# A change to a kernel

A Trainium2 kernel in Tile. Each change is traced through the code before it is run; then its result is given, and at the end why.

## The inputs

From the reference program:

~~~python
D_MODEL = 1024
BATCH = 1
SEQ = 256
DEPTH = 2
D_FF = 2816
N_EVEN = (DEPTH + 1) // 2
N_ODD = DEPTH // 2
N_ADA = 9
EPS = 1e-6
NEG_INF = -1e30
Q_BLOCK = 128
CONV_WIDTH = 512
CONV_GROUPS = 8
CONV_TAPS = 3
MLA_HEADS = 8
MLA_NOPE = 64
MLA_ROPE = 32
MLA_V = 64
Q_LORA = 256
KV_LORA = 128
ROPE_THETA = 10000.0
HY_IN = 3 * CONV_WIDTH + Q_LORA + KV_LORA + MLA_ROPE
HY_MIX = CONV_WIDTH + MLA_HEADS * MLA_V
NSA_HEADS = 16
NSA_KV_HEADS = 2
NSA_GROUP = NSA_HEADS // NSA_KV_HEADS
NSA_DK = 64
CMP_BLOCK = 32
CMP_STRIDE = 16
CMP_HID = 128
SLC_BLOCK = 64
N_SEL = 8
WINDOW = 512
FORCE_SCORE = 1e4
NSA_KV_W = 2 * NSA_KV_HEADS * NSA_DK
NSA_IN = NSA_HEADS * NSA_DK + 3 * NSA_KV_W + 3 * NSA_HEADS
HEAD_DIM = 64
MEM_DIM = D_MODEL // 4
MEM_HEADS = MEM_DIM // HEAD_DIM
MEM_LEN = 256
FOX_DIM = D_MODEL - MEM_DIM
FOX_HEADS = FOX_DIM // HEAD_DIM
CONV_DIM = D_MODEL - MEM_DIM
CONV_WIDTH_2 = 31
D_FF_2 = ((8 * D_MODEL // 3 + 127) // 128) * 128
N_EXPERTS = 8
TOP_K = 2
DEPTH_3 = 1
def setup_inputs(seed=0):
    out = dict(first_inputs(seed))
    for name, value in second_inputs(seed + 1).items():
        if name != "x":
            out[name + "_2"] = value
    for name, value in third_inputs(seed + 2).items():
        if name != "x":
            out[name + "_3"] = value
    return out
def setup_inputs(seed=0):
    import zlib
    import numpy as np
    out = dict(_drawn_inputs(seed))
    spreads = {}
    factors = {'hy_q_norm': 7.921,
     'hy_kv_norm': 8.0,
     'nsa_cmp_pe': 3.291,
     'nsa_gate_b': 6.179,
     'norm_mix_2': 4.004,
     'norm_mem_2': 8.0,
     'g_mq_2': 8.0,
     'g_mk_2': 8.0,
     'fox_g_q_2': 5.473,
     'fox_g_k_2': 4.301,
     'conv_b_in_2': 5.188,
     'conv_ln_g_2': 2.843,
     'conv_ln_b_2': 3.45,
     'q_norm_g_3': 5.06,
     'k_norm_g_3': 4.608,
     'norm_xattn_g_3': 6.756,
     'norm_mem_g_3': 4.302,
     'xq_norm_g_3': 7.039,
     'xk_norm_g_3': 6.845,
     'conv_b_3': 36.603,
     'norm_ffn_g_3': 3.67}
    for name, (base, spread) in spreads.items():
        noise = np.random.default_rng([zlib.crc32(name.encode()), seed]).standard_normal(out[name].shape)
        drawn = base * np.exp(spread * noise) if base else spread * noise
        out[name] = __import__('jax').numpy.asarray(drawn.astype(out[name].dtype))
    for name, factor in factors.items():
        out[name] = (out[name] * factor).astype(out[name].dtype)
    return out
~~~

## The kernel

This version passes the check below. Parts that the changes do not touch are left out, as marked.

~~~python
import math
from contextlib import ExitStack
import numpy as np
import concourse.bass as bass
import concourse.tile as tile
from concourse import mybir
from concourse.bass import ds
from concourse.masks import make_identity
F32 = mybir.dt.float32
F32R = mybir.dt.float32r
BF = mybir.dt.bfloat16
I32 = mybir.dt.int32
# ... lines 13 to 18 left out
KD = D // P
# ... lines 20 to 26 left out
class Packed:
# ... lines 28 to 47 left out
    def fill(self, arrays):
# ... lines 49 to 63 left out
def column_table():
# ... lines 65 to 81 left out
        cols.append((n, 8, lambda a, n=n: chunked(a[n + "_3"][0])))
# ... lines 83 to 92 left out
    cols.append(("xq_norm_g", 2, lambda a: chunked(a["xq_norm_g_3"][0])))
# ... lines 94 to 132 left out
class Norm:
# ... lines 134 to 165 left out
    def turn(self, t, halves=(0, 1)):
        bd, nc = self.bd, self.bd.nc
        a, b = self.a, self.b
        sl = slice(t * P, (t + 1) * P)
        hs = []
        for i in halves:
            c0 = 4 * i
            p = bd.ps()
            for c in range(4):
                nc.tensor.transpose(p[:, c * P:(c + 1) * P], self.xn[t][:, (c0 + c) * P:(c0 + c + 1) * P], bd.ident)
            hv = bd.tmp().rearrange("p (c q) -> p c q", q=P)
            if b is None:
                nc.vector.tensor_tensor(hv, p.rearrange("p (c q) -> p c q", q=P),
                                        a[:, c0:c0 + 4, None].to_broadcast([P, 4, P]), op=OP.mult)
            else:
                for c in range(4):
                    k = c0 + c
                    if i:
                        nc.vector.tensor_scalar(hv[:, c], p[:, c * P:(c + 1) * P], a[:, k:k + 1], b[:, k:k + 1],
                                                op0=OP.mult, op1=OP.add)
                    else:
                        nc.scalar.activation(hv[:, c], p[:, c * P:(c + 1) * P], AF.Identity, scale=a[:, k:k + 1],
                                             bias=b[:, k:k + 1])
            hs.append((c0, hv))
        for c0, hv in hs:
            bd.store_split((self.dst[0][:, c0:c0 + 4, sl], self.dst[1][:, c0:c0 + 4, sl]), hv)
# ... lines 192 to 195 left out
class Router(Norm):
# ... lines 197 to 206 left out
    def turn(self, t):
        bd, nc = self.bd, self.bd.nc
        zt = []
        for c in range(0, KD, 4):
            p = bd.transposes(self.xn[t][:, c * P:], 4)
            z = bd.tmp().rearrange("p (c q) -> p c q", q=P)
            (nc.scalar.copy if c else nc.vector.tensor_copy)(z, p)
            zt += [z[:, k] for k in range(4)]
        lp = bd.ps()
        for k, z in enumerate(zt):
            bd.mm(lp[:, :8], z, self.wr[:, k], k == 0, k == KD - 1)
        lg, rank = self.lg[:, t], self.rank[:, t]
        nc.vector.tensor_copy(lg, lp[:, :8])
        a, b = (bd.tile(bd.rp, [P, 8, 8], n) for n in ("la", "lb"))
        mine, theirs = lg[:, :, None].to_broadcast([P, 8, 8]), lg[:, None, :].to_broadcast([P, 8, 8])
        nc.vector.tensor_tensor(b, theirs, mine, op=OP.is_equal)
        nc.vector.tensor_tensor(a, theirs, mine, op=OP.is_gt)
        nc.vector.tensor_tensor(b, b, self.lower, op=OP.mult)
        nc.vector.tensor_tensor(a, a, b, op=OP.add)
        nc.vector.tensor_reduce(rank, a, axis=AX.X, op=OP.add)
        nc.vector.tensor_scalar(self.mask[:, t], rank, 2.0, None, op0=OP.is_lt)
class Build:
    RAW, PART, SPLIT = 6, 1024, 4
    ON_DVE = (31, 31, 31, 4, 0, 0)
    def __init__(self, tc, pk, consts, out, stop=None, start=None, plan=None):
# ... lines 232 to 237 left out
        self.bg, self.pending, self.fill = [], [], []
# ... lines 239 to 260 left out
        return self.pp.tile([P, 512], F32, tag="ps", name=self.name("ps"))
# ... lines 262 to 298 left out
    def defer(self, f, wait=0):
        self.pending.append((f, wait))
    def run_pending(self, last=False):
        fs, self.pending = self.pending, []
        for f, wait in fs:
            if wait and not last:
                self.pending.append((f, wait - 1))
            else:
                f()
    def feed(self, n=1):
        for _ in range(min(n, len(self.fill))):
            self.fill.pop(0)()
    def drain(self):
        while self.fill:
# ... lines 313 to 382 left out
    def token_gemm(self, ps, xs, w, first, last):
        wh, wl = w
        for k, (a, b) in enumerate(xs):
# ... lines 386 to 388 left out
    def chunks(self, xs, k0=0, k1=None):
# ... lines 390 to 393 left out
    def gemm(self, xs, groups, skew=False, half=None):
        kc = len(xs)
        outs, tiles = [], []
        for key, idx, cols in groups:
            w = sum(c1 - c0 for c0, c1 in cols)
            step = min(kc, 2048 // w)
            ps = [self.ps()[:, :w] for _ in range(2)]
            outs.append(ps)
            for k0 in range(0, kc, step):
                tiles.append((ps, key, idx, k0, min(kc, k0 + step), cols))
        if skew:
            ws = [self.wtile(key, idx, k0, k1, cols) for _, key, idx, k0, k1, cols in tiles]
        for t in range(2 if skew else 1):
            for i, (ps, key, idx, k0, k1, cols) in enumerate(tiles):
                if skew and t == 0 and i == len(tiles) - 1:
                    self.run_pending()
                w = ws[i] if skew else self.wtile(key, idx, k0, k1, cols)
                for u in ([t] if skew else range(2)):
                    self.token_gemm(ps[u], self.of(xs, u, k0, k1), w, k0 == 0, k1 == kc)
                    self.feed()
                if i == len(tiles) - 1:
                    self.late += t == 1 or not skew
                elif not skew or t == 1:
                    self.free()
                if not skew and i == min(1, len(tiles) - 1):
                    self.run_pending()
            if half is not None:
                half(t, [ps[t] for ps in outs])
        return outs
    def channel_gemm(self, xs, key, idx, cols, outs):
        kc = len(xs)
        tiles = [(k0, k0 + 4, self.wtile(key, idx, k0, k0 + 4, cols)) for k0 in range(0, kc, 4)]
        for c, out in enumerate(outs):
# ... lines 427 to 433 left out
            if c == 0:
                self.run_pending()
            self.feed()
        self.late += len(tiles)
    def out_steps(self, xs, key, idx, norm=None, gate=None, held=3):
# ... lines 439 to 457 left out
        for i, (k0, k1) in enumerate(tiles[:-held]):
            w = self.wtile(key, idx, k0, k1, [(0, D)])
            for t in range(2):
                for n in range(2):
                    work(t, n, k0, k1, w)
                if i == 0 and t == 0:
                    self.run_pending()
# ... lines 465 to 468 left out
        for n in range(2):
            for i, (k0, k1) in enumerate(tiles[-held:]):
# ... lines 471 to 475 left out
            if n == 0:
                self.run_pending()
# ... lines 478 to 485 left out
        for n in range(2):
            for i, w in enumerate(ws):
                work(1, n, *w)
                if n:
                    if i == 0:
                        if norm is not None:
                            norm.turn(0)
# ... lines 493 to 495 left out
        if norm is not None:
            norm.scale(1)
            self.defer(lambda: norm.turn(1))
# ... lines 499 to 599 left out
    def add_rows(self, t, n, ps, gate=None):
# ... lines 601 to 606 left out
        nc.vector.tensor_tensor(x, ps, x, op=OP.add)
    def ffn(self, ka, ia, a0, kb, ib, b0, kd, idn, norm=None, gate=None):
        nc, tc = self.nc, self.tc
        xs = self.chunks(self.hT)
        with tc.tile_pool(name=self.name("ffn"), bufs=1) as pool:
            gs = self.pair(pool, [P, FF // P, S], "gT")
            def finish(t, pa, pb, n, c0):
# ... lines 614 to 617 left out
                self.defer(lambda: self.turn_split(g, n // P, t, gs, c0))
            for j in range(5):
                groups = [(k, i, [(o + 512 * j, o + 512 * j + 512)]) for k, i, o in ((ka, ia, a0), (kb, ib, b0))]
                pa, pb = self.gemm(xs, groups, j == 0)
                for t in range(2):
                    finish(t, pa[t], pb[t], 512, 4 * j)
            if ka == kb:
                pc, = self.gemm(xs, [(ka, ia, [(a0 + 2560, a0 + FF), (b0 + 2560, b0 + FF)])])
                pa, pb = [p[:, :256] for p in pc], [p[:, 256:] for p in pc]
            else:
                pa, pb = self.gemm(xs, [(k, i, [(o + 2560, o + FF)]) for k, i, o in ((ka, ia, a0), (kb, ib, b0))])
# ... lines 629 to 643 left out
    def attend(self, pool, jobs):
        for step in self.attend_steps(pool, jobs):
            if step == "end":
                self.drain()
            elif step == "more" or len(self.fill) > 2:
                self.feed()
    def attend_steps(self, pool, jobs):
# ... lines 651 to 661 left out
        def scores(u):
            nk, causal = u["nk"], u["job"]["causal"]
            s = u["s"] = self.ps()
            for i, (q, k, _) in enumerate(u["sub"]):
# ... lines 666 to 682 left out
        def turn(u, i):
            n = len(u["sub"]) * u["nk"] // P
            p = self.transposes(u["e"], n)
            et = self.tile(pool, [P, 512], "et", 3)
            u["et"] = et[:, :n * P].rearrange("p (c q) -> p c q", q=P)
            if i % 2:
                nc.scalar.copy(u["et"], p)
            else:
                nc.vector.tensor_copy(u["et"], p)
        def values(u):
# ... lines 693 to 695 left out
            for i, (_, _, v) in enumerate(u["sub"]):
# ... lines 697 to 708 left out
        for i in range(n + 4):
# ... lines 710 to 712 left out
            if 0 <= i - 2 < n:
                turn(units[i - 2], i)
# ... lines 715 to 730 left out
    def attend_out(self, pool, jobs, xs, key, idx, norm=None, gate=None):
# ... lines 732 to 743 left out
    def head_rstd(self, xs, n, d):
# ... lines 745 to 747 left out
        for i, x in enumerate(xs):
# ... lines 749 to 808 left out
    def memory_turns(self, n, gains):
        n.a, n.dst = self.col(gains), self.pair(self.hp, [P, KD, S], "hT")
        for t in range(2):
            for half in range(2):
                n.turn(t, (half,))
                yield
        yield
    def memory_gemms(self, hT, key, idx, groups, finish):
        xs = self.chunks(hT)
        for g, cols in groups:
            ps = [self.ps() for _ in range(2)]
            for b in range(2):
                w = self.wtile(key, idx, 4 * b, 4 * b + 4, [cols])
                for t in range(2):
                    self.token_gemm(ps[t], self.of(xs, t, 4 * b, 4 * b + 4), w, b == 0, b == 1)
                    if t == 0:
                        self.run_pending()
# ... lines 826 to 830 left out
    def memory_2(self, n):
        nc = self.nc
        for i in range(2):
            k = self.kept[i][:, :512]
            v = self.kept[i][:, 512:]
            def finish(_, ps, i=i, k=k, v=v):
# ... lines 837 to 841 left out
                def turn():
                    for t in range(2):
                        self.head_T(ys[t], 4, self.col(f"g_mk{i}"), kt.rearrange("p (j q) -> p j q", j=2), t)
                    nc.gpsimd.dma_start(k, kt)
                self.defer(turn, 1)
            yield from self.memory_turns(n, f"norm_mem{i}")
            yield from self.memory_gemms(n.dst, "w_mem_kv_2", i, [(0, (0, 512))], finish)
        self.run_pending(True)
    def memory_3(self, n):
        nc = self.nc
        def finish(g, ps):
            for t, y in enumerate(self.cross_norm(ps)):
                def turn(t=t, y=y):
                    k = self.tmp()
                    self.cross_T(y, "xk_norm_g", k.rearrange("p (c q) -> p c q", c=4), 0, 0)
                    d = self.kept3[:, g * D:(g + 1) * D].rearrange("p (c q) -> p c q", c=4)
                    nc.gpsimd.dma_start(d[:, :, t * P:(t + 1) * P], k.rearrange("p (c q) -> p c q", c=4))
                self.defer(turn, 1)
# ... lines 860 to 863 left out
        self.run_pending(True)
# ... lines 865 to 877 left out
    def refill(self, steps, n):
        self.fill += [lambda: next(steps, None)] * n
# ... lines 880 to 891 left out
    def head_norm(self, xs, n):
# ... lines 893 to 895 left out
        for k, x in enumerate(xs):
# ... lines 897 to 906 left out
    def cross_norm(self, xs):
        nc = self.nc
        r = self.head_rstd(xs, 2, 256)
        ys = []
        for k, x in enumerate(xs):
            y = self.tmp()
            for h in range(2):
                o, i, s = y[:, h * 256:(h + 1) * 256], x[:, h * 256:(h + 1) * 256], r[:, 2 * k + h:2 * k + h + 1]
                if h:
                    nc.scalar.activation(o, i, AF.Copy, scale=s)
                else:
                    nc.vector.tensor_scalar(o, i, s, None, op0=OP.mult)
            ys.append(y)
        return ys
    def cross_T(self, y, g, dst, c0, t):
        p = self.transposes(y, 4)
        d = dst[:, c0:c0 + 4, t * P:(t + 1) * P]
        if t:
            for c in range(4):
                self.nc.scalar.activation(d[:, c], p[:, c], AF.Copy, scale=self.col(g, c % 2))
        else:
            self.nc.vector.tensor_tensor(d.rearrange("p (h c) q -> p h c q", c=2), p.rearrange("p (h c) q -> p h c q", c=2),
                                         self.col(g, 0, 2)[:, None, :, None].to_broadcast([P, 2, 2, P]), op=OP.mult)
# ... lines 930 to 944 left out
    def hybrid(self, norm):
        tc, nc = self.tc, self.nc
        xs = self.chunks(self.hT)
        with ExitStack() as ctx:
            outer = ctx.enter_context(tc.tile_pool(name=self.name("hy"), bufs=1))
            conv = self.pair(outer, [P, 4, S], "conv")
            qT = self.tile(outer, [96, 8, S], "qT")
            kT = self.tile(outer, [96, 8, S], "kT")
            v = self.tile(outer, [P, 2, 8, 64], "v")
            with tc.tile_pool(name=self.name("hyi"), bufs=1) as pool:
                low, = self.gemm(xs, [("hy_w_in", 0, [(1536, 1952)])], True)
# ... lines 956 to 960 left out
                for t in range(2):
                    for j, c in enumerate(parts):
                        nc.scalar.activation(cn[t][:, c], low[t][:, c], AF.Square, accum_out=ms[:, 2 * j + t:2 * j + t + 1])
                for j, n in enumerate((256, 128)):
                    nc.vector.tensor_scalar(ms[:, 2 * j:2 * j + 2], ms[:, 2 * j:2 * j + 2], 1 / n, EPS, op0=OP.mult, op1=OP.add)
                r = self.rsqrt(self.small(4, tag="msr"), ms, 4)
                for t in range(2):
                    for j, c in enumerate(parts):
# ... lines 969 to 977 left out
                def turn():
                    for t in range(2):
                        p = self.transposes(cn[t], 3)
                        h = self.tmp()
                        for c in range(3):
                            g = self.col("hy_q_norm", c) if c < 2 else self.col("hy_kv_norm", 0)
                            nc.scalar.activation(h[:, c * P:(c + 1) * P], p[:, c], AF.Copy, scale=g)
                        sl = slice(t * P, (t + 1) * P)
                        self.store_split((cs[0][:, :, sl], cs[1][:, :, sl]),
                                         h[:, :384].rearrange("p (c q) -> p c q", q=P))
                self.defer(turn, 1)
# ... lines 989 to 1007 left out
                kp = self.gemm(ck, [("hy_w_ukv", 0, [(c, c + 512)]) for c in (0, 512)])
                for t in range(2):
# ... lines 1010 to 1015 left out
                    self.defer(lambda k=k, t=t: self.heads_T(kT, k, 8, 96, t), 1)
                qp = self.gemm(cq, [("hy_w_uq", 0, [(c, c + 384)]) for c in (0, 384)])
                for t in range(2):
# ... lines 1019 to 1022 left out
                    self.defer(lambda q=q, t=t: self.heads_T(qT, q, 8, 96, t), 1)
                conv_part(2)
                conv_part(3)
                self.run_pending(True)
            with tc.tile_pool(name=self.name("hya"), bufs=1) as pool:
                mix = self.pair(pool, [P, 4, S], "mix")
                jobs = []
                for t in range(2):
                    heads = [(qT[:, h, t * P:(t + 1) * P], kT[:, h], lambda b, h=h: v[:, b, h]) for h in range(8)]
# ... lines 1032 to 1036 left out
    def nsa(self, norm):
        tc, nc = self.tc, self.nc
        xs = self.chunks(self.hT)
        with ExitStack() as ctx:
            outer = ctx.enter_context(tc.tile_pool(name=self.name("ns"), bufs=1))
            qT = self.tile(outer, [P, 8, S], "qT")
# ... lines 1043 to 1048 left out
            with tc.tile_pool(name=self.name("nsi"), bufs=1) as pool:
# ... lines 1050 to 1052 left out
                for i, j in enumerate((0, 0, 1)):
# ... lines 1054 to 1057 left out
                pc, pk = self.gemm(xs, [("nsa_w_in", 0, [(1024, 1536)]), ("nsa_w_in", 0, [(1536, 1840)])], True)
                for t in range(2):
# ... lines 1060 to 1069 left out
                    def turn(t=t, kvc=kvc):
                        self.heads_T(kvT, kvc, 2, P, t)
                        p = self.ps()
                        for j in range(2):
                            nc.tensor.transpose(p[:, j * P:(j + 1) * P], kv[:, t, j * 256:j * 256 + P], self.ident)
                        nc.vector.tensor_copy(kT[:, :, t * P:(t + 1) * P], p[:, :256].rearrange("p (j q) -> p j q", q=P))
                    self.defer(turn)
                mem = self.memory_rows("mem_2")
                pq, = self.gemm(xs, [("nsa_w_in", 0, [(0, 512)])])
                qs = [self.tile(pool, [P, 8, 2, 64], "q", 2) for _ in range(2)]
                for t in range(2):
                    (nc.scalar.copy if t else nc.vector.tensor_copy)(qs[t][:, :, 0], pq[t].rearrange("p (r d) -> p r d", d=64))
# ... lines 1082 to 1092 left out
                pq, = self.gemm(xs, [("nsa_w_in", 0, [(512, 1024)])])
                self.drain()
                hs = next(steps)
                for t in range(2):
                    (nc.scalar.copy if t else nc.vector.tensor_copy)(qs[t][:, :, 1], pq[t].rearrange("p (r d) -> p r d", d=64))
                for t in range(2):
                    self.heads_T(qT, qs[t].rearrange("p r g d -> p r (g d)"), 8, P, t)
# ... lines 1100 to 1111 left out
            with tc.tile_pool(name=self.name("nsa"), bufs=1) as pool:
                mix = self.pair(pool, [P, KD, S], "mix")
                jobs, more = [], {}
                for t in range(2):
# ... lines 1116 to 1118 left out
                    qh = [qT[(h // 8) * 64:(h // 8) * 64 + 64, h % 8, ts] for h in range(16)]
# ... lines 1120 to 1201 left out
    def fox(self, norm):
        tc, nc = self.tc, self.nc
        xs = self.chunks(self.hT)
        with ExitStack() as ctx:
            outer = ctx.enter_context(tc.tile_pool(name=self.name("fx"), bufs=1))
            qT = self.tile(outer, [66, 12, S], "qT")
# ... lines 1208 to 1211 left out
            with tc.tile_pool(name=self.name("fxi"), bufs=1) as pool:
# ... lines 1213 to 1220 left out
                p, = self.gemm(xs, [("fox_w_in_2", 0, [(2304, 2572)])], True)
# ... lines 1222 to 1228 left out
                for t, y in enumerate(self.head_norm([q[:, 12:] for q in p], 4)):
                    self.defer(lambda y=y, t=t: self.head_T(y, 4, self.col("g_mq0"), mq, t))
# ... lines 1231 to 1237 left out
                self.defer(sums)
                for w, dst, g in ((768, kT, gk), (0, qT, gq)):
                    ps = self.gemm(xs, [("fox_w_in_2", 0, [(w + o, w + o + 384)]) for o in (0, 384)])
                    for t in range(2):
# ... lines 1242 to 1256 left out
                        def turn(y=y, dst=dst, g=g, t=t):
                            f = y.rearrange("p h d -> p (h d)")
                            for h in range(0, 12, 4):
                                tr = self.transposes(f[:, h * 66:], 4, 66)
                                d = dst[:, h:h + 4, t * P:(t + 1) * P]
                                if h == 4:
                                    nc.vector.tensor_scalar(d, tr, g, None, op0=OP.mult)
                                else:
                                    nc.scalar.activation(d, tr, AF.Copy, scale=g)
                        self.defer(turn)
                ps = self.gemm(xs, [("fox_w_in_2", 0, [(1536 + 384 * i, 1920 + 384 * i)]) for i in range(2)])
# ... lines 1268 to 1272 left out
                self.run_pending()
            with tc.tile_pool(name=self.name("fxa"), bufs=1) as pool:
                mix = self.pair(pool, [P, KD, S], "mix")
                jobs = []
                for t in range(2):
                    o = self.tile(pool, [P, D], "o")
                    jobs.append(self.memory_job(t, mq, mk, mv, o[:, 768:]))
                    heads = [(qT[:, h, t * P:(t + 1) * P], kT[:, h], lambda b, h=h: v[:, b, h]) for h in range(12)]
# ... lines 1281 to 1286 left out
    def conformer(self, norm):
        tc, nc = self.tc, self.nc
        xs = self.chunks(self.hT)
        with ExitStack() as ctx:
            outer = ctx.enter_context(tc.tile_pool(name=self.name("cf"), bufs=1))
# ... lines 1292 to 1335 left out
            def on_pe(pool, c):
# ... lines 1337 to 1340 left out
                self.fill += [lambda a=a, b=b: piece(a, b) for a, b in zip(k, k[1:])]
            with tc.tile_pool(name=self.name("cfi"), bufs=1) as pool:
                p, q = self.gemm(xs, [("conv_w_in_2", 0, [(1536, 1792)]), ("conv_w_in_2", 0, [(1280, 1536), (512, 768)])], True)
# ... lines 1344 to 1347 left out
                def turn():
                    b = [self.ps() for _ in range(2)]
                    for t in range(2):
                        for i in range(4):
                            o = (i // 2) * S + t * P
                            nc.tensor.transpose(b[i % 2][:, o:o + P], ys[t][:, i * P:(i + 1) * P], self.ident)
                    for c in range(2):
                        glu(4 + c, b[c][:, :S], b[c][:, S:])
                    for t in range(2):
                        self.head_T(ms[t], 4, self.col("g_mq1"), mq, t)
                    self.refill(self.attend_steps(pool, jobs), 10)
# ... lines 1359 to 1362 left out
                self.defer(turn)
# ... lines 1364 to 1383 left out
            with tc.tile_pool(name=self.name("cfn"), bufs=1) as pool:
                mu = self.ps()[:, :S]
                for i, c in enumerate((4, 5, 0, 1, 3, 2)):
# ... lines 1387 to 1414 left out
                for i, _ in enumerate(self.out_steps(self.chunks(mix), "conv_w_out_2", 0, norm)):
# ... lines 1416 to 1424 left out
    def route(self, outer):
# ... lines 1426 to 1431 left out
        with tc.tile_pool(name=self.name("rt"), bufs=1) as pool:
# ... lines 1433 to 1435 left out
            self.run_pending()
# ... lines 1437 to 1496 left out
    def experts(self, pool, todo, hooks=None):
# ... lines 1498 to 1500 left out
        def up(e, j):
            xs, _, _, weights = todo[e]
            ps = []
            for kind in ("gate", "up"):
# ... lines 1505 to 1508 left out
                if kind == "gate":
                    self.run_pending()
# ... lines 1511 to 1516 left out
            def turn():
                self.store_split(hs, self.transposes(g, 4))
            self.defer(turn)
        def down(e, j):
# ... lines 1521 to 1530 left out
            if j == 6:
# ... lines 1532 to 1541 left out
                self.defer(back)
        seq = [(e, j) for e in range(len(todo)) for j in range(7)]
        for i, (e, j) in enumerate(seq):
# ... lines 1545 to 1549 left out
        self.run_pending()
        down(*seq[-1])
        self.run_pending()
    def moe(self):
        tc, nc = self.tc, self.nc
        with ExitStack() as ctx:
            outer = ctx.enter_context(tc.tile_pool(name=self.name("moe"), bufs=1))
            slot = self.load("slot", outer)
            zs, mask, gate, pos, most = self.route(outer)
            with tc.tile_pool(name=self.name("moi"), bufs=1) as pool:
                todo, hooks = [], {}
                def prepare(e0):
                    es = (e0, e0 + 1)
                    (xt, sg, ot), steps = self.gather(pool, zs, slot, *([a[:, :, e] for e in es] for a in (pos, mask, gate)), 2)
                    for i, e in enumerate(es):
# ... lines 1565 to 1625 left out
                self.mm(o[:, P:], us[1][:, g * P:(g + 1) * P], m[:, S:], False, True)
            for p in ps:
                ys.append(self.tile(pool, [P, 512], "py", 2))
                nc.scalar.copy(ys[-1], p)
        def project():
            for i in range(2):
                p = self.ps()
                for g in (2 * i, 2 * i + 1):
                    c = slice((g % 2) * S, (g % 2 + 1) * S)
                    self.mm(p[:, c], pw[:, g], ys[i][:, c], True, True)
                z = self.tmp()
                nc.vector.tensor_tensor(z.rearrange("p (g q) -> p g q", g=2), p.rearrange("p (g q) -> p g q", g=2),
                                        self.col("pool_scale", 2 * i, 2)[:, :, None].to_broadcast([P, 2, S]), op=OP.mult)
                c = slice(2 * i, 2 * i + 2)
                self.store_split((mix[0][:, c], mix[1][:, c]), z.rearrange("p (g q) -> p g q", g=2))
        return pool_tokens, project
    def third_mix(self, norm):
        tc, nc = self.tc, self.nc
        xs = self.chunks(self.hT)
        with ExitStack() as ctx:
            outer = ctx.enter_context(tc.tile_pool(name=self.name("tm"), bufs=1))
            mix = self.pair(outer, [P, KD, S], "mix")
            qT = self.tile(outer, [P, 4, S], "qT")
            kT = self.tile(outer, [P, 4, S], "kT")
            v = self.tile(outer, [P, 2, 512], "v")
            with tc.tile_pool(name=self.name("tmi"), bufs=1) as pool:
                tab = self.load("rope3", pool)
                means = self.load("means", pool)
                tabs = []
                for k in ("q_norm_g_3", "k_norm_g_3"):
                    g = self.load_row(k, 0, 64, pool)
                    for c in range(2):
                        w = self.tile(pool, [P, 2, 2, 32], f"w{k}{c}")
                        nc.gpsimd.tensor_tensor(w, tab[:, c * 64:(c + 1) * 64].rearrange("p (t d) -> p t d", t=2)[:, :, None, :]
                                                .to_broadcast([P, 2, 2, 32]), g.rearrange("p (i d) -> p i d", i=2)[:, None, :, :]
                                                .to_broadcast([P, 2, 2, 32]), op=OP.mult)
                        tabs.append(w.rearrange("p t i d -> p t (i d)"))
                def half(t, ps):
                    r = self.head_rstd(ps, 8, 64)
                    for i, dst in enumerate((qT, kT)):
                        y, a, b = (self.tile(pool, [P, 8, 64], n, 2) for n in ("ry", "ra", "rb"))
                        rk = r[:, 8 * i:8 * i + 8].rearrange("p (i j) -> p i j", i=2)
                        nc.vector.tensor_tensor(y.rearrange("p (j i) d -> p i j d", i=2),
                                                ps[i].rearrange("p (i j d) -> p i j d", i=2, d=64),
                                                rk[:, :, :, None].to_broadcast([P, 2, 4, 64]), op=OP.mult)
                        wide = lambda w: w[:, None, t].to_broadcast([P, 8, 64])
                        nc.vector.tensor_tensor(a, y, wide(tabs[2 * i]), op=OP.mult)
                        nc.vector.tensor_tensor(b, y, wide(tabs[2 * i + 1]), op=OP.mult)
                        z = self.tile(pool, [P, 8, 64], "z", 4)
                        nc.vector.tensor_tensor(z[:, :, :32], a[:, :, :32], b[:, :, 32:], op=OP.subtract)
                        nc.vector.tensor_tensor(z[:, :, 32:], a[:, :, 32:], b[:, :, :32], op=OP.add)
                        def turn(z=z, dst=dst):
                            nc.scalar.copy(dst[:, :, t * P:(t + 1) * P], self.transposes(z.rearrange("p h d -> p (h d)"), 4))
                        self.defer(turn, t)
                self.gemm(xs, [("w_in_3", 0, [(w, w + 512)]) for w in (512, 1024)], True, half)
                pu, = self.gemm(xs, [("w_in_3", 0, [(0, 512)])])
                steps = self.pooling(pu, mix, pool, means)
                p, = self.gemm(xs, [("w_in_3", 0, [(1536, 2048)])])
                for t in range(2):
                    nc.scalar.copy(v[:, t], p[t])
                for f in steps:
                    f()
                self.run_pending(True)
            with tc.tile_pool(name=self.name("tma"), bufs=1) as pool:
                jobs = []
                row = lambda h: slice((h // 4) * 64, (h // 4) * 64 + 64)
                for t in range(2):
                    heads = [(qT[row(h), h % 4, t * P:(t + 1) * P], kT[row(h), h % 4], lambda b, h=h: v[:, b, h * 64:(h + 1) * 64])
                             for h in range(8)]
                    o = self.tile(pool, [P, 512], "o", 2)
                    jobs.append({"t": t, "heads": heads, "scale": 0.125, "causal": True, "dv": 64, "out": self.scaled_out(o, 64),
                                 "done": self.half_done(o, 4, t, mix, 4)})
                self.attend_out(pool, jobs, self.chunks(mix), "w_out_3", 0, norm)
    def cross(self, norm):
        tc, nc = self.tc, self.nc
        xs = self.chunks(self.hT)
        with ExitStack() as ctx:
            outer = ctx.enter_context(tc.tile_pool(name=self.name("xa"), bufs=1))
            qT = self.tile(outer, [P, KD, S], "qT")
            kT = self.tile(outer, [P, KD, S], "kT")
# ... lines 1706 to 1716 stand in the diff
                    ts = slice(t * P, (t + 1) * P)
                    heads = [([qT[:, 2 * h, ts], qT[:, 2 * h + 1, ts]], [kT[:, 2 * h], kT[:, 2 * h + 1]],
                              lambda b, h=h: v[:, b, h * 256:(h + 1) * 256]) for h in range(4)]
                    o = self.tile(pool, [P, D], "o")
                    jobs.append({"t": t, "heads": heads, "scale": 256 ** -0.5, "causal": False, "dv": 256,
                                 "out": self.scaled_out(o, 256), "done": self.half_done(o, 8, t, mix, 0)})
                self.attend_out(pool, jobs, self.chunks(mix), "w_xo_3", 0, norm)
    def conv_ffn(self):
        tc, nc = self.tc, self.nc
        xs = self.chunks(self.hT)
        with tc.tile_pool(name=self.name("cff"), bufs=1) as pool:
            gs = self.pair(pool, [P, FF // P, S], "gT")
            cols = lambda j: [(o + j * 256, o + j * 256 + 256) for o in (0, FF)]
            def finish(j, ps):
                ys = {}
                for c in range(2):
                    for half in range(2):
                        f, p = 22 * half + 2 * j + c, ps[half][:, c * S:(c + 1) * S]
                        y = ys[c, half] = self.tile(pool, [P, S], "cy", 4)
                        nc.scalar.activation(y, p, AF.Identity, scale=self.col("conv_w3", 88 + f), bias=self.col("conv_b3", f))
                        for k in (1, 0):
                            n = 2 - k
                            nc.vector.scalar_tensor_tensor(y[:, n:], p[:, :S - n], self.col("conv_w3", 44 * k + f), y[:, n:],
                                                           op0=OP.mult, op1=OP.add)
                for c in range(2):
                    a, b = ys[c, 0], ys[c, 1]
                    nc.scalar.activation(a, a, AF.Silu)
                    nc.vector.tensor_tensor(a, a, b, op=OP.mult)
                    self.store_split((gs[0][:, 2 * j + c], gs[1][:, 2 * j + c]), a)
            for j, p in enumerate(self.gemm(xs, [("w_up_3", 0, cols(j)) for j in range(2)], True)):
                ys = [self.tile(pool, [P, 512], "cz", 4) for _ in range(2)]
                nc.scalar.copy(ys[0], p[0])
                nc.vector.tensor_copy(ys[1], p[1])
                def turn(j=j, ys=ys):
                    ps = [self.ps() for _ in range(2)]
                    for t in range(2):
                        for i in range(4):
                            o = (i % 2) * S + t * P
                            nc.tensor.transpose(ps[i // 2][:, o:o + P], ys[t][:, i * P:(i + 1) * P], self.ident)
                    finish(j, ps)
                self.defer(turn, j)
            for j in range(2, FF // 256):
                ps = [self.ps() for _ in range(2)]
                outs = [ps[half][:, c * S:(c + 1) * S] for half in range(2) for c in range(2)]
                self.channel_gemm(xs, "w_up_3", 0, cols(j), outs)
                finish(j, ps)
            self.out_gemm(self.chunks(gs), "w_down_3", 0)
    def final_norm(self):
        nc = self.nc
        with self.tc.tile_pool(name="fn", bufs=1) as pool:
            g = self.load_row("final_g", 0, D, pool)
            for t in range(2):
                r = self.rstd(self.x[:, t], D, self.tmp(D, F32, "xn", 2))
                nc.vector.scalar_tensor_tensor(self.x[:, t], self.x[:, t], r, g, op0=OP.mult, op1=OP.mult)
    def whole_norm(self, n):
        n.ready()
        n.all(0)
        for half in range(2):
            n.stats(1, half)
        n.turn(0)
        n.scale(1)
        self.pump()
        self.defer(lambda: n.turn(1))
    def begin(self):
        n = self.ada_norm(0, 0)
        with self.tc.tile_pool(name="early", bufs=1) as self.early:
            self.ada_setup()
            for i in range(12):
                self.ada_load()
                if i == 2:
                    self.load_x()
            for t in range(2):
                self.background(6)
                n.all(t, True)
            self.pump(cut=False)
            n.ready()
        n.turn(0)
        self.pump()
        n.turn(1)
    def dump(self):
# ... lines 1797 to 1800 left out
    def run(self):
# ... lines 1802 to 1829 left out
        with ExitStack() as ctx:
# ... lines 1831 to 1848 left out
            with tc.tile_pool(name="op", bufs=1) as pool:
# ... lines 1850 to 1858 left out
                self.run_pending()
                self.dump()
_INS = ['x', 'c', 'positions', 'ada_w', 'ada_b', 'norm_g', 'final_g', 'ff_w13', 'ff_w2', 'hy_w_in', 'hy_conv_w',
# ... lines 1862 to 1867 left out
        'norm_xattn_g_3', 'norm_mem_g_3', 'w_xq_3', 'w_xkv_3', 'xq_norm_g_3', 'xk_norm_g_3', 'w_xo_3',
        'norm_ffn_g_3', 'w_up_3', 'conv_w_3', 'conv_b_3', 'w_down_3']
def trace(nc, inputs, plan, stop=None, dbg=None):
# ... lines 1871 to 1883 left out
    arrays = pk.fill(inputs)
# ... lines 1885 to 1898 left out
~~~

## The check

Each version is built for the chip and then run in the instruction-level simulator with its race detector on. The run must end, and the outputs must be finite and agree with the reference within bounds. A version can fail by a data race, a semaphore race, a deadlock, NaN or inf, wrong values, a read of memory that it has not written, or a refusal by the build. The simulator fills memory that was never written with NaN and refuses most reads of bytes that still belong to an earlier tile. Tile gives a tile its slot at its first write; tiles of one tag take their slots in the order in which the code first writes them, while other ready work may be reordered; a deadlock over slots is found when the kernel is built. The race detector takes semaphore waits and drains, with what follows from them, as order. Queue order serves between TensorE's matmuls and transposes, except in the row-tile case below; on another engine it does not order a compute instruction's write after an earlier compute instruction's read, whatever the distance. It also counts as data races, when nothing orders them, two engines on one PSUM bank and 32-partition quadrant, reads included; two matmuls from different row tiles of one tiling mode into one bank and quadrant; and two Pool instructions in which different Q7 cores both read or both write the same 16 partitions, the cores being counted from each operand's start partition. A wait on an engine's compute instruction covers its earlier compute instructions. Most reads of SBUF or PSUM bytes last written under another tensor's name are refused, padding included.

## Change 1, to the kernel above

~~~diff
--- before.py
+++ after.py
@@ -1706,11 +1706,11 @@
             v = self.tile(outer, [P, 2, D], "v")
             nc.gpsimd.dma_start(kT.rearrange("p c q -> p (c q)"), self.kept3[:, :2 * D])
             nc.gpsimd.dma_start(v.rearrange("p t d -> p (t d)"), self.kept3[:, 2 * D:])
-            pq = self.gemm(xs, [("w_xq_3", 0, [(i * 512, i * 512 + 512)]) for i in range(2)], True)
+            def half(t, ps):
+                for i, y in enumerate(self.cross_norm(ps)):
+                    self.defer(lambda i=i, y=y: self.cross_T(y, "xq_norm_g", qT, 4 * i, t))
+            self.gemm(xs, [("w_xq_3", 0, [(i * 512, i * 512 + 512)]) for i in range(2)], True, half)
             with tc.tile_pool(name=self.name("xaa"), bufs=1) as pool:
-                for i in range(2):
-                    for t, y in enumerate(self.cross_norm(pq[i])):
-                        self.cross_T(y, "xq_norm_g", qT, 4 * i, t)
                 mix = self.pair(pool, [P, KD, S], "mix")
                 jobs = []
                 for t in range(2):
~~~

### Trace

1. The diff in order.
   - Hunk part a: `pq = self.gemm(..., True)` becomes `def half(t, ps)` plus the same gemm with `half` as callback. It touches the two PSUM tiles per token (tag "ps", `[P, 512]`, one bank each), the `tmp` tiles made in `cross_norm`, the `pending` list and `qT` `[P, 8, S]`.
   - Hunk part b: the loop calling `cross_norm(pq[i])` and `cross_T(y, "xq_norm_g", qT, 4 * i, t)` goes away from the head of the "xaa" pool. The writes of `qT` now come only from deferred lambdas. No semaphore is written by hand.

2. Does the callback receive the right operands? The list `outs` holds one `[ps0, ps1]` per column group, and `half(t, [ps[t] for ps in outs])` passes the two 512-column groups of token block t. In `cross_norm`, k is then the group, r has columns `2 * k + h` in 0..3, and each y is `[P, 512]`. The old call had k as token and i as group. Statistics are per row and per 256 columns, so the values agree. `enumerate` now gives i = group, and `4 * i` places chunks 0-3 and 4-7. This closes.

3. Are the lambda captures right? `i=i, y=y` are bound as defaults. The name t is the argument of that call of `half`, so the lambdas of t=0 keep 0 and those of t=1 keep 1. This closes.

4. When is `half(0)` called, and is its accumulation complete? With D=1024, kc=8, w=512: `step = min(8, 4)`, so there are four weight tiles, two per group. For t=0 the loop does i=0..3 with `token_gemm(ps[0], ...)`; the last piece of each group has `k1 == kc`, and `half` is called after i=3. Both groups of block 0 are finished. Block 1 uses the separate tiles `ps[1]`, so VectorE and ScalarE reads of block 0 sit in other banks. Operand legality: `cross_norm` reads one PSUM input into an SBUF tmp, and TensorE transposes that tmp from SBUF. This closes.

5. When do the lambdas run? `run_pending` in a skewed gemm is guarded by `skew and t == 0 and i == len(tiles) - 1`, that is t=0, i=3, before `half(0)`. At t=1 the guard is false for i=0..3, and the other call needs `not skew`. So after the gemm, `pending` holds four entries: (t=0, i=0), (t=0, i=1), (t=1, i=0), (t=1, i=1), unless a `feed` callback flushed the first two. The last two are queued after the final `feed` of the gemm, so nothing inside it can flush them.

6. Does anything between the gemm and attention flush them? The code that follows is `mix = self.pair(...)`, then the loop that builds slices `qT[:, 2 * h, ts]` in `heads`, the tiles `o`, `jobs.append(...)`, and `self.attend_out(...)`. None of these printed lines calls `run_pending`. Compare consumers: `hybrid` and `third_mix` end their input pools with `self.run_pending(True)`, and `fox` with `self.run_pending()`, all before their jobs are attended. `cross` has no counterpart.

7. Could attention itself flush them? The printed part of `attend_steps` has `scores(u)` looping over `for i, (q, k, _) in enumerate(u["sub"])`, then `turn` and `values`; printed `attend` has only `drain` and `feed`. Parts of `attend_steps` and the body of `attend_out` are left out. The printed flush nearest after is in `out_steps`, at `if n == 0: self.run_pending()`, which follows a gemm step on `mix`, the product of attention. By the printed lines, that is too late for scores.

8. What do scores read? For the first job, t=0, h=0, they use `qT[:, 0, 0:128]` and `qT[:, 1, 0:128]`. The only writer of `qT` is `cross_T`, in unrun lambdas. `kT` and `v` are filled by DMAs from `kept3`, so those reads are sound. Tile orders accesses as traced: the score reads come before the `qT` writes, which at best become later writers waiting on those reads. No dependency can move the writer ahead. The bytes were not written under the name `qT`.

9. Remaining place: four `tmp` tiles y stay live across attention. The ring size is in omitted lines, so a slot cycle is possible but not established.

10. Forecast: the values, captures and banks close; the missing flush before `attend_out` does not. The first matmul of the cross scores reads `qT` before any write, on every schedule. That ranks above the possible `tmp` cycle. The residual doubt is a flush in omitted attention lines. The expected failure is a read of memory never written.

Verdict before the run: it reads memory that it has not written, or goes out of bounds (chance of passing: 12 in 100).

### Result

The version read memory that it had not written, or went out of bounds.

~~~text
RuntimeError: Attempt to read data for sbuf tensor qT_4923_24580 (id: 4051) accessed memory that's potentially conflicting with
  - mixh_4740_23731 (line 535, 
~~~

## Trying a fix

Steps 5 to 8 found this fault: the four `cross_T` lambdas stay in `pending` while the scores read `qT`. The message names `qT_4923_24580` (id 4051) as the tensor read, and `mixh_4740_23731`, likely an earlier phase's `mix`, as holder of the bytes; its text is cut after line 535.

~~~diff
--- before.py
+++ after.py
@@ -1711,4 +1711,5 @@
                     self.defer(lambda i=i, y=y: self.cross_T(y, "xq_norm_g", qT, 4 * i, t))
             self.gemm(xs, [("w_xq_3", 0, [(i * 512, i * 512 + 512)]) for i in range(2)], True, half)
+            self.run_pending(True)
             with tc.tile_pool(name=self.name("xaa"), bufs=1) as pool:
                 mix = self.pair(pool, [P, KD, S], "mix")
~~~

The call runs all four lambdas after the gemm and before attention, so both column halves of `qT` are written for both token blocks before any score reads them. Entries left from the preceding norm were already flushed at t=0, i=3. The remaining risk is the `tmp` ring: four tiles `y` are live at once, against two or so in the old loop, and its depth is in left-out lines. `PSUM` tiles are released by `cross_norm` before the transposes. Chance of passing: 84 in 100.

The patched version passed the check.

The run confirms that flushing the queue before attention is enough, and that the live `tmp` tiles fit; it was not run on a chip. The patch cures the fault and keeps the per-block `cross_norm`. It gives up deferring the `cross_T` turns into attention. All four have wait 0, so `True` is not needed for them. A flush just before `attend_out` would also serve by the printed order; that place was not tested.

## Why change 1 failed

By the stated check, most reads of bytes that still belong to an earlier tile are refused. Tile tracks dependencies in the order traced, so a later write cannot serve an earlier read. Before the change, the loop called `cross_T` inline ahead of `attend_out`, which put every write of `qT` before the scores.

A chip would be harmed (not run): by the code's order the scores would multiply stale bytes.

The trace in hindsight. The forecast of the failure was right. Steps 5 to 8 decided it, and they hold. The four weight tiles, the four queued turns, and `qT` chunks 0 and 1 for head 0 agree with the code.

Steps 7 and 8 lean on left-out lines of `attend_steps` and `attend_out`; the result settles that nothing in them wrote all of `qT` in time. Step 9 left a slot cycle over four live `tmp` tiles open. The failing version reached the read check, so no such cycle stopped its build; the patched version uses up all four before attention starts, and it passes.

To carry over. When inline work is moved into a deferred queue, find the exact call that empties the queue between the last `defer` and the first reader; a flush inside the producing gemm may run before the callback queues anything.
